# A change to a kernel

A Trainium2 kernel in Tile. Each change is traced through the code before it is run; then its result is given, and at the end why.

## The inputs

From the reference program:

~~~python
D_MODEL = 2048
BATCH = 1
SEQ = 256
DEPTH = 2
N_MIXERS = 2
N_S5_LAYERS = (DEPTH + N_MIXERS - 1) // N_MIXERS
N_ATTN_LAYERS = DEPTH // N_MIXERS
S5_GROUP = 16
S5_GROUPS = D_MODEL // S5_GROUP
S5_STATE = 64
S5_DIRS = 2
S5_DT_MIN = 1e-3
S5_DT_MAX = 1e-1
HEAD_DIM = 64
N_Q_HEADS = D_MODEL // HEAD_DIM
N_KV_HEADS = 4
GQA_GROUP = N_Q_HEADS // N_KV_HEADS
WINDOW = 128
BLOCK = 128
ROPE_THETA = 10000.0
D_FF = 4 * D_MODEL
NORM_EPS = 1e-6
NEG_INF = -1e30
kernel_name = "hybrid_s5_swa_sqrelu_encoder"
~~~

The reference program's inputs, by name, type and shape:

~~~text
x: float32 [1, 256, 2048]
positions: int32 [1, 256]
s5_norm: float32 [1, 2048]
s5_a_re: float32 [1, 2, 128, 64]
s5_a_im: float32 [1, 2, 128, 64]
s5_log_step: float32 [1, 2, 128]
s5_b_re: float32 [1, 2, 128, 64, 16]
s5_b_im: float32 [1, 2, 128, 64, 16]
s5_c_re: float32 [1, 2, 128, 16, 64]
s5_c_im: float32 [1, 2, 128, 16, 64]
s5_d: float32 [1, 2048]
s5_w_glu_a: float32 [1, 2048, 2048]
s5_w_glu_b: float32 [1, 2048, 2048]
attn_norm: float32 [1, 2048]
attn_w_qkv: float32 [1, 2048, 2560]
attn_q_gain: float32 [1, 64]
attn_k_gain: float32 [1, 64]
attn_sink: float32 [1, 32]
attn_w_o: float32 [1, 2048, 2048]
mlp_norm: float32 [2, 2048]
mlp_w_up: float32 [2, 2048, 8192]
mlp_w_down: float32 [2, 8192, 2048]
~~~

## The kernel

This version passes the check below. Parts that the changes do not touch are left out, as marked.

~~~python
import math
from contextlib import ExitStack
import numpy as np
import concourse.bass as bass
import concourse.tile as tile
from concourse import mybir
from concourse.masks import make_identity
F32 = mybir.dt.float32
F32R = mybir.dt.float32r
I32 = mybir.dt.int32
AF = mybir.ActivationFunctionType
ALU = mybir.AluOpType
AX = mybir.AxisListType
P = 128
D = 2048
L = 256
FF = 8192
G = 128
T = 4
NC = L // T
KT = D // P
EPS = 1e-6
KQ = ((1, 2, 3, 0), (0, 1, 2, 3))
NEG = -1e30
HS = ((0, 5, 6, 7, 12, 13, 14, 15, 16), (1, 9, 10, 11, 19, 20, 21, 22, 23))
class Arena:
    def __init__(self, pool, bounds):
        self.pool, self.live = pool, {}
        self.slots = [[lo, hi, None, None] for lo, hi in zip(bounds, bounds[1:])]
    def get(self, name, shape, dtype=F32, top=False, at=None, lo=0):
        size = -(-int(np.prod(shape)) // 32) * 32
        kind = F32R if dtype == F32R else F32
        fits = []
        for s in self.slots:
            regs = sorted(r for r in self.live.values() if s[0] <= r[0] < s[1])
            if regs and s[2] != kind:
                continue
            end = max(s[0], lo)
            for a, b in regs + [(s[1], s[1])]:
                if at is not None:
                    if end <= at and at + size <= a:
                        fits.append((s, at))
                elif a - end >= size:
                    fits.append((s, a - size if top else end))
                end = max(end, b)
        assert fits and name not in self.live, (name, size, at, self.live)
        s, at = fits[-1 if top else 0]
        if s[2] != kind:
            tag = "slot%d" % s[0]
            s[2], s[3] = kind, self.pool.tile([P, s[1] - s[0]], kind, name=tag, tag=tag)
        self.live[name] = (at, at + size)
        at -= s[0]
        v = s[3][:, at:at + int(np.prod(shape))]
        if dtype != kind:
            v = v.bitcast(dtype)
        if len(shape) > 1:
            ax = "abcdef"[:len(shape)]
            v = v.rearrange("p (%s) -> p %s" % (" ".join(ax), " ".join(ax)), **dict(zip(ax, shape)))
        return v
    def free(self, *names):
        for n in names:
            for k in [k for k in self.live if k == n or k.startswith(n + "#")]:
                del self.live[k]
    def ring(self, name, n, shape, dtype=F32, at=None, lo=0):
        size = -(-int(np.prod(shape)) // 32) * 32
        return Ring([self.get("%s#%d" % (name, i), shape, dtype, at=None if at is None else at + i * size, lo=lo)
                     for i in range(n)])
class Ring:
    def __init__(self, tiles):
        self.tiles, self.i = tiles, -1
    def next(self):
        self.i = (self.i + 1) % len(self.tiles)
        return self.tiles[self.i]
class Scope:
    def __init__(self, ar, name, bufs, lo=0):
        self.ar, self.name, self.bufs, self.rings, self.lo = ar, name, bufs, {}, lo
    def reserve(self, name, n, dtype=F32, bufs=None):
        if name not in self.rings:
            self.rings[name] = self.ar.ring(self.name + "." + name, bufs or self.bufs, [n],
                                            F32R if dtype == F32R else F32, lo=self.lo)
    def tile(self, shape, dtype, name, bufs=None):
        n = int(np.prod(shape[1:]))
        self.reserve(name, n, dtype, bufs)
        t = self.rings[name].next()[:, :n]
        if dtype not in (F32, F32R):
            t = t.bitcast(dtype)
        if len(shape) > 2:
            ax = "abcdef"[:len(shape) - 1]
            t = t.rearrange("p (%s) -> p %s" % (" ".join(ax), " ".join(ax)), **dict(zip(ax, shape[1:])))
        return t
    def close(self):
        for n in self.rings:
            self.ar.free(self.name + "." + n)
def interleave(main, *others):
    others = [[g, r, 0.0] for g, r in others]
    for _ in main:
        for o in list(others):
            o[2] += o[1]
            while o[2] >= 1:
                o[2] -= 1
                if next(o[0], o) is o:
                    others.remove(o)
                    break
    for o in others:
        for _ in o[0]:
            pass
def later(g, n):
    for _ in range(n):
        yield
    yield from g
def drain(g):
    for _ in g:
        pass
class Kernel:
    def __init__(self, ctx, tc, d):
        self.ctx, self.tc, self.nc, self.d = ctx, tc, tc.nc, d
        nc = tc.nc
        self.const = ctx.enter_context(tc.tile_pool(name="const", bufs=1))
        self.ps = ctx.enter_context(tc.tile_pool(name="ps", bufs=8, space=bass.MemoryType.PSUM))
        self.dram = ctx.enter_context(tc.tile_pool(name="dram", bufs=8, space=bass.MemoryType.DRAM))
        self.small = ctx.enter_context(tc.tile_pool(name="small", bufs=2))
        self.ident = self.const.tile([P, P], F32, name="ident")
        make_identity(nc, self.ident)
        self.ones = self.const.tile([P, P], F32, name="ones")
        nc.vector.memset(self.ones, 1.0)
        self.ar = Arena(self.const, [0, 7168, 13312, 15360, 19456, 23552, 31744, 39936, 44032, 48128, 49664, 52224])
    def bank(self):
        return self.ps.tile([P, 512], F32, name="bank")
    def rsqrt_steps(self, y, v, n):
        e = self.nc.vector
        hv = self.small.tile([P, n], F32, name="rs_h")
        t = self.small.tile([P, n], F32, name="rs_t")
        e.tensor_scalar(y.bitcast(I32), v.bitcast(I32), -0.5, 1597463007.0, op0=ALU.mult, op1=ALU.add)
        e.tensor_scalar_mul(hv, v, -0.5)
        for _ in range(3):
# ... lines 136 to 143 left out
    def rsqrt(self, y, v, n):
        drain(self.rsqrt_steps(y, v, n))
    def exp_steps(self, out, x, n, pool):
        v = self.nc.vector
        k = pool.tile([P, n], F32, name="ex_k")
        r = pool.tile([P, n], F32, name="ex_r")
        e = pool.tile([P, n], I32, name="ex_e")
        xc = pool.tile([P, n], F32, name="ex_x")
# ... lines 152 to 171 left out
    def sincos_steps(self, s, c, x, n, pool):
        nc, v = self.nc, self.nc.vector
        k = pool.tile([P, n], F32, name="sc_k")
        r = pool.tile([P, n], F32, name="sc_r")
        h = pool.tile([P, n], F32, name="sc_h")
# ... lines 177 to 198 left out
    def sincos(self, *a):
        drain(self.sincos_steps(*a))
    def cmul(self, e, o, a, b, t):
        e.tensor_mul(t[0], a[0], b[0])
        e.tensor_mul(t[1], a[1], b[1])
        e.tensor_sub(o[0], t[0], t[1])
        e.tensor_mul(t[0], a[0], b[1])
        e.tensor_mul(t[1], a[1], b[0])
        e.tensor_add(o[1], t[0], t[1])
    def s5_setup(self):
        nc, d, ar = self.nc, self.d, self.ar
# ... lines 210 to 219 left out
        self.msk = ar.get("msk", [16], at=48128)
        self.dcol = ar.get("dcol", [32], at=48160)
        nc.scalar.dma_start(self.msk, d["dmask"])
        nc.scalar.dma_start(self.dcol, d["dcol"])
        self.u = [ar.get("u%d" % h, [32, 2, NC], at=(39936, 19456)[h]) for h in range(2)]
        self.tab = ar.get("tab", [3, T, G], at=44032)
        self.ta = ar.get("ta", [2, G, 10], at=49664)
        self.lsc = ar.get("lsc", [3, G], at=48320)
        u2 = [ar.get("u2%d" % h, [32, 2, T * 16], at=(15360, 27648)[h]) for h in range(2)]
        sq = ar.get("sq", [64, 16], at=14336)
        tp = Scope(ar, "st", 1, 45952)
        tb = Scope(ar, "sb", 1, 23552)
        rstd = self.small.tile([P, T], F32, name="rstd")
        def norm():
            ss = tp.tile([P, 2, T], F32, name="ss")
            for h in range(2):
                for t in range(T):
                    a.activation(sq[:, :32], xc[:, h, :, t, :], AF.Square, accum_out=ss[:, h, t:t + 1])
                yield
            sps = self.bank()
            for h in range(2):
                pe.matmul(sps[:, :T], lhsT=dd, rhs=ss[:, h], start=(h == 0), stop=(h == 1))
            ms = tp.tile([P, T], F32, name="ms")
            v.tensor_scalar(ms, sps[:, :T], 1.0 / D, EPS, op0=ALU.mult, op1=ALU.add)
            for h in range(2):
                gb = gn[:, h].rearrange("p (g o c) -> p g o c", g=32, o=1).broadcast_to([P, 32, T, 16])
                g.tensor_mul(xc[:, h], xc[:, h], gb)
            self.ms = ms
        def scale(h):
            for t in range(T):
                xb = xc[:, h, :, t, :].rearrange("p g (o c) -> p g o c", o=1).broadcast_to([P, 32, 2, 16])
                o = u2[h].rearrange("p g x (t c) -> p g x t c", t=T)[:, :, :, t, :]
                a.mul(o, xb, rstd[:, t:t + 1])
                yield
        def utrans(h):
            for i in range(0, 32, 4):
                yield
                b = self.bank()
                for j in range(4):
                    pe.transpose(b[:, j * P:(j + 1) * P], u2[h][:, i + j].rearrange("p x c -> p (x c)"), self.ident)
                a.copy(self.u[h][:, i:i + 4].rearrange("p g r c -> p (g r c)"), b)
        def u_scale():
            with self.tc.issue_after(self.evac.ins):
                drain(scale(1))
            ar.free("xc")
        def u_trans(h):
            drain(utrans(h))
            ar.free("u2%d" % h)
        def tables():
            are, aim, lst = prm[:, 0], prm[:, 1], prm[:, 2]
            step, mag, xr, xi, sn, cs = (tp.tile([P, G], F32, name=n) for n in ("step", "mag", "xr", "xi", "sn", "cs"))
            lam = self.lam = tb.tile([P, 2, 5, G], F32, name="lam")
            t2 = self.t2 = tb.tile([P, 2, 5, G], F32, name="t2")
# ... lines 273 to 282 left out
        def powers():
            lam, t2 = self.lam, self.t2
            for o, x, n in ((2, 1, 1), (3, 1, 2)):
                ov, av = lam[:, :, o:o + n], lam[:, :, x:x + n]
                br, bi = (lam[:, i:i + 1, x + n - 1:x + n].broadcast_to([P, 2, n, G]) for i in range(2))
                tv = t2[:, :, 0:n]
                v.tensor_mul(ov, av, br)
                v.tensor_mul(tv, av, bi)
                v.tensor_sub(ov[:, 0], ov[:, 0], tv[:, 1])
                v.tensor_add(ov[:, 1], ov[:, 1], tv[:, 0])
            H = P // 2
            tab = self.tab
            for lo in (0, H):
                s = slice(lo, lo + H)
                lr = lam[s, 0, 0:T] if lo else lam[s, 0, 0:T][:, ::-1]
                li = lam[s, 1, 0:T] if lo else lam[s, 1, 0:T][:, ::-1]
                a.copy(tab[s, 1], lr)
                v.scalar_tensor_tensor(tab[s, 0], lr, -1.0, li, op0=ALU.mult, op1=ALU.subtract)
                v.tensor_sub(tab[s, 2], li, lr)
            a.copy(self.lsc[:, 0], lam[:, 0, 4])
            a.mul(self.lsc[:, 1], lam[:, 1, 4], -1.0)
            a.copy(self.lsc[:, 2], lam[:, 1, 4])
        interleave(tables(), (later(norm(), 12), 0.5))
        drain(self.rsqrt_steps(rstd, self.ms, T))
        drain(scale(0))
        with self.tc.issue_after(self.rs.ins):
            powers()
        ar.free("sq", "gn", "dd")
        def out_tables():
            H = P // 2
# ... lines 313 to 315 left out
            den, nr = (tp.tile([P, G], F32, name=n) for n in ("step", "mag"))
            f = tb.tile([P, 2, G], F32, name="f")
# ... lines 318 to 332 left out
            fl = tb.tile([P, 2, 5, G], F32, name="fl")
            fb = [f[:, i:i + 1].broadcast_to([P, 5, G]) for i in range(2)]
            self.cmul(g, (fl[:, 0], fl[:, 1]), (lam[:, 0], lam[:, 1]), fb, (t2[:, 0], t2[:, 1]))
            yield
            ta = self.ta
            for dr in range(2):
                s = slice(dr * H, (dr + 1) * H)
                fr, fi = (fl[s, i] if dr == 0 else fl[s, i, ::-1] for i in range(2))
                for k, x, src, sg in ((0, 0, fr, 1.0), (0, 1, fi, -1.0), (1, 0, fi, -1.0), (1, 1, fr, -1.0)):
                    o = ta[x * H:(x + 1) * H, k, :, dr * 5:dr * 5 + 5].rearrange("p g s -> p s g")
                    a.mul(o, src, sg)
                    yield
        self.u_trans = u_trans
        return out_tables, u_scale, (tp, tb)
    def s5_a(self, h):
        nc, d = self.nc, self.d
        v, g, a, pe = nc.vector, nc.gpsimd, nc.scalar, nc.tensor
        H = P // 2
        e = v if h == 0 else g
        u, tab = self.u[h], self.tab
        def statein(b, pin):
            for i in range(0, 8, 4):
                bk = self.bank()
                for j in range(4):
                    gl = b * 8 + i + j
                    for ri in range(2):
                        for dr in range(2):
                            uu = u[:, gl // 2, gl % 2, :] if dr == 0 else u[:, gl // 2, gl % 2, ::-1]
                            c = (4 * ri + j) * NC
                            pe.matmul(bk[dr * H:(dr + 1) * H, c:c + NC],
                                      lhsT=pin[:, i + j, ri, dr * H:(dr + 1) * H], rhs=uu, start=True, stop=True)
                o = self.st[h][:, :, :, b * 8 + i:b * 8 + i + 4].rearrange("p k r g -> p r g k")
                self.evac = a.copy(o, bk.rearrange("p (r g k) -> p r g k", r=2, g=4))
        prev = None
        for b in range(8):
            g0 = h * 64 + b * 8
            bc = self.r_bca.next()
            nc.sync.dma_start(bc, d["bca"][h * 8 + b])
            bs = self.r_bs.next()
            e.tensor_add(bs, bc[:, 0], bc[:, 1])
            q = self.r_q.next()
            for k, src in ((0, bc[:, 1]), (1, bs), (2, bc[:, 0])):
                tb = tab[:, k, :, g0:g0 + 8].rearrange("p t (g o) -> p g t o", o=1).broadcast_to([P, 8, T, 16])
                sb = src.rearrange("p g (o c) -> p g o c", o=1).broadcast_to([P, 8, T, 16])
                e.tensor_mul(q[:, :, k], tb, sb)
                yield
            pin = self.r_pin.next()
            for i in range(0, 8, 2):
                bk = self.bank()
                for j in range(2):
                    qf = q[:, i + j].rearrange("p k t c -> p (k t c)")
                    for ri in range(2):
                        pe.transpose(bk[:, (2 * j + ri) * P:(2 * j + ri + 1) * P], qf[:, ri * H:ri * H + P], self.ident)
                po = pin[:, i:i + 2].rearrange("p g r c -> p (g r c)")
                if h == 0 and i == 6:
                    v.tensor_copy(po, bk)
                else:
                    self.evac = a.copy(po, bk)
                yield
            if prev is not None:
                if b == 1:
                    self.u_trans(h)
                    self.st.append(self.ar.get("st%d" % h, [NC, 2, 64], at=(31744, 23552)[h]))
                statein(*prev)
                yield
            prev = (b, pin)
        statein(*prev)
        yield
    def s5_lambda(self):
        self.lb = self.bank()[:, :384].rearrange("p (k g) -> p k g", k=3)
        self.nc.scalar.copy(self.lb, self.lsc)
    def s5_scan(self, h, after=None):
        v = self.nc.vector
        st, y = self.st[h], self.y[h]
        lb = self.lb[:, :, h * 64:(h + 1) * 64]
        lr, li = lb[:, 0:1].broadcast_to([P, 2, 64]), lb[:, 1:3]
        x = self.bank()[:, :128].rearrange("p (r g) -> p r g", r=2)
        for k in range(1, NC):
            with self.tc.issue_after(after.ins) if after and k == 1 else ExitStack():
                v.tensor_mul(x, lr, st[:, k - 1])
                v.tensor_mul(y, li, st[:, k - 1, ::-1])
            v.tensor_add(x, x, st[:, k])
            self.scanned = v.tensor_add(st[:, k], x, y)
            yield
    def s5_expand_steps(self, e, h, b, at):
        nc, d = self.nc, self.d
        g0 = h * 64 + b * 8
        bc = (self.r_bcv if e is nc.vector else self.r_bc).next()
        nc.sync.dma_start(bc, d["cp"][h * 8 + b])
        E = self.ex[h, b] = self.ar.get("E%d%d" % (h, b), [8, 10, 16], at=at)
        w = self.wt[e is nc.gpsimd]
        for dr in range(2):
            o = E[:, :, 5 * dr:5 * dr + 5, :]
            yield
            for k, dst in ((0, o), (1, w)):
                tb = self.ta[:, k, g0:g0 + 8, dr * 5:dr * 5 + 5].rearrange("p g (s o) -> p g s o", o=1).broadcast_to([P, 8, 5, 16])
                cb = bc[:, k, :, dr, :].rearrange("p g (o c) -> p g o c", o=1).broadcast_to([P, 8, 5, 16])
                e.tensor_mul(dst, tb, cb)
            e.tensor_add(o, o, w)
    def s5_expand(self, *a):
        drain(self.s5_expand_steps(*a))
    def s5_kern(self, h, b):
        nc, d = self.nc, self.d
        g = nc.gpsimd
        u = h * 8 + b
        bp = self.r_bp.next()
        nc.sync.dma_start(bp, d["bp"][u])
        E = self.ex[h, b]
        bk = self.bank()
        for j in range(8):
            q, c = j % 4, j // 4 * 160
            nc.tensor.matmul(bk[q * 32:(q + 1) * 32, c:c + 160], lhsT=bp[:, j],
                             rhs=E[:, j].rearrange("p s c -> p (s c)"), start=True, stop=True)
        md = self.r_md.next()
        mb = self.msk.rearrange("p (o c) -> p o c", o=1).broadcast_to([P, 2, 16])
        db = self.dcol[:, u * 2:u * 2 + 2].rearrange("p (g o) -> p g o", o=1).broadcast_to([P, 2, 16])
        g.tensor_mul(md, mb, db)
        kk = self.r_kk.next()
        nc.scalar.copy(kk[:, :, 48:208], bk[:, :320].rearrange("p (g c) -> p g c", g=2))
        if (h, b // 2) not in self.scr:
            self.scr[h, b // 2] = self.dram.tile([32, 4, 2, 512], F32, name="scr")
        scr = self.scr[h, b // 2]
        def finish():
            g.tensor_add(kk[:, :, 48:64], kk[:, :, 48:64], md)
            for q in range(4):
                nc.sync.dma_start(scr[:, q, b % 2], kk[q * 32:(q + 1) * 32].rearrange("p g c -> p (g c)"))
        return finish
    def s5_gather(self, h, m, at):
        tp = self.tp[h, m] = self.ar.get("tp%d%d" % (h, m), [16, 64], at=at)
        scr = self.scr[h, m].rearrange("p q x (s c) -> p (q x s) c", c=256)
        for dr in range(2):
            for s in range(T):
                w = (3 - s if dr == 0 else 12 - s) * 16
                self.nc.sync.dma_start(tp[dr * 64 + s * 16:dr * 64 + s * 16 + 16], scr[dr * 16:dr * 16 + 16, :, w:w + 64])
    def s5_kk(self, *ats):
        r = Ring([self.ar.get("kk#%d" % at, [2, 256], at=at) for at in ats])
        for kk in r.tiles:
            self.nc.gpsimd.memset(kk[:, :, 0:48], 0.0)
            self.nc.gpsimd.memset(kk[:, :, 208:256], 0.0)
        return r
    def s5_shift(self, h, b, eng):
        a = self.nc.scalar
        H = P // 2
        so = self.so[h, b] = self.r_so.next()
        sv = self.st[h][:, :, :, b * 8:(b + 1) * 8].rearrange("p k r g -> p g r k")
        for ri, cp in ((0, a.copy), (1, eng)):
            s = slice(ri * H, (ri + 1) * H)
            cp(so[s, :, 0, 1:NC], sv[0:H, :, ri, 0:NC - 1])
            cp(so[s, :, 1, 0:NC - 1], sv[H:P, :, ri, 0:NC - 1][:, :, ::-1])
    def s5_out(self, h, b):
        pe = self.nc.tensor
        H = P // 2
# ... lines 485 to 506 left out
    def s5_ztrans(self, h, kq):
        z = self.zt[h, kq]
        bk = self.bank()
        for t in range(T):
            self.nc.tensor.transpose(bk[:, t * P:(t + 1) * P], z[:, t], self.ident)
        bv = bk.rearrange("p (t r c) -> p r t c", t=T, r=2)
        o = [self.z[h][:, kq, :, i].rearrange("p r (t c) -> p r t c", t=T) for i in range(2)]
        self.nc.scalar.copy(o[0], bv)
        self.nc.vector.tensor_sub(o[1], bv, o[0].bitcast(F32))
    def wload(self):
        if self.wsrc:
            src = self.wsrc.pop(0)
            if src is None:
                self.wring(D)
                src = self.wsrc.pop(0)
            raw, hi, lo = (r.next() for r in self.wr)
            self.nc.sync.dma_start(raw, src)
            self.nc.scalar.copy(hi, raw)
            e = self.nc.gpsimd if len(self.wsrc) in self.wpool else self.nc.vector
            e.tensor_sub(lo, raw, hi.bitcast(F32))
            self.wq.append((hi, lo))
    def wring(self, n):
        ar = self.ar
        ar.free("wraw", "whi", "wlo")
        at = ((9216, 10240), (13312, 14336, 15360), (16384, 17408, 18432)) if n < D else \
            ((19456, 21504), (7168, 9216, 11264), (13312, 15360, 17408))
        self.wr = [Ring([ar.get("%s#%d" % (m, o), [n], dt, at=o) for o in a])
                   for m, dt, a in zip(("wraw", "whi", "wlo"), (F32, F32R, F32R), at)]
    def wnext(self, ahead=1):
        while len(self.wq) < 1 + ahead and self.wsrc and not (self.wq and self.wsrc[0] is None):
            self.wload()
        return self.wq.pop(0)
    def mm3(self, out, xh, xl, wh, wl, first, last):
        pe = self.nc.tensor
        pe.matmul(out, lhsT=xh, rhs=wh, start=first, stop=False)
        pe.matmul(out, lhsT=xl, rhs=wh, start=False, stop=False)
        pe.matmul(out, lhsT=xh, rhs=wl, start=False, stop=last)
    def norm_begin(self, n):
        self.gain_src = self.d["gains"][n]
        self.act = self.ar.get("act", [KT, 2, L], F32R, at=23552)
        self.ss = self.small.tile([P, 2, 4], F32, name="ss")
    def norm_gain(self, cb):
        gain = self.tmp.tile([P, 512], F32, name="gain")
        self.nc.sync.dma_start(gain, self.gain_src[:, cb * 512:(cb + 1) * 512])
        return gain
    def norm_pre(self, cb, tt, gain, hg):
        nc = self.nc
        r = self.resid[:, tt, cb * 512:(cb + 1) * 512]
        nc.gpsimd.tensor_mul(hg, r, gain)
        sq = self.tmp.tile([P, 512], F32, name="sq")
        nc.scalar.activation(sq, r, AF.Square, accum_out=self.ss[:, tt, cb:cb + 1])
    def norm_post(self, cb, tt, hg):
        nc = self.nc
        bk = self.bank()
        for j in range(4):
            nc.tensor.transpose(bk[:, j * P:(j + 1) * P], hg[:, j * P:(j + 1) * P], self.ident)
        o = self.act[:, cb * 4:(cb + 1) * 4, :, tt * P:(tt + 1) * P]
        bv = bk.rearrange("p (k c) -> p k c", k=4)
        nc.scalar.copy(o[:, :, 0], bv)
        nc.vector.tensor_sub(o[:, :, 1], bv, o[:, :, 0].bitcast(F32))
    def norm_end(self, tt):
        nc = self.nc
        if tt == 0:
            self.rstd = self.small.tile([P, 2], F32, name="rstd")
        ms = self.small.tile([P, 1], F32, name="ms")
        nc.vector.reduce_sum(ms, self.ss[:, tt, :], axis=AX.X)
        nc.vector.tensor_scalar(ms, ms, 1.0 / D, EPS, op0=ALU.mult, op1=ALU.add)
        self.rsqrt(self.rstd[:, tt:tt + 1], ms, 1)
    def rstd_row(self, rb):
        nc = self.nc
        bk = self.bank()
        for tt in range(2):
            dg = self.small.tile([P, P], F32, name="dg")
            nc.vector.tensor_scalar_mul(dg, self.ident, self.rstd[:, tt:tt + 1])
            nc.tensor.matmul(bk[:, tt * P:(tt + 1) * P], lhsT=self.ones, rhs=dg, start=True, stop=True)
        nc.vector.tensor_copy(rb, bk[:, :L])
    def zk(self, kt):
        return self.z[kt // 8][:, KQ[kt // 8][(kt % 8) // 2], kt % 2]
    def glu_mm(self, bk, kts):
        n = 1
        for i, kt in enumerate(kts):
            if i % n == 0:
                wh, wl = self.wnext()
                n = wh.shape[1] // 1024
                wh, wl = (w.rearrange("p (n x c) -> p n x c", n=n, x=2) for w in (wh, wl))
            for tt in range(2):
                xh, xl = (self.zk(kt)[:, j, tt * P:(tt + 1) * P] for j in range(2))
                for x in range(2):
                    self.mm3(bk[tt][x], xh, xl, wh[:, i % n, x], wl[:, i % n, x], kt == kts[0], kt == kts[-1])
            yield
    def glu_banks(self):
        return [[self.bank() for _ in range(2)] for _ in range(2)]
# ... lines 599 to 615 left out
    def glu_post(self, cb, bk):
# ... lines 617 to 620 left out
        for tt in range(2):
# ... lines 622 to 627 left out
            sg = self.tmp.tile([P, 512], F32, name="sq")
            nc.scalar.activation(sg, yb, AF.Sigmoid)
            y = self.tmp.tile([P, 512], F32, name="hg")
# ... lines 631 to 638 left out
    def glu_rest(self):
        post = None
        for cb in range(4):
            bk = self.glu_banks() if cb else self.bk0
            mm = self.glu_mm(bk, range(8, KT)) if cb else self.mm0
            if post is None:
                drain(mm)
            else:
                next(mm)
                interleave(mm, (post, 0.7))
            post = self.glu_post(cb, bk)
        return post
    def mlp(self, nxt, fin):
        nc, ar = self.nc, self.ar
# ... lines 653 to 655 left out
        rb = pool.tile([P, L], F32, name="rb", bufs=1)
        hTs = [ar.get("hT#%d" % i, [n, L], at=o) for i, (n, o) in enumerate(((32, 31744), (16, 39936), (16, 44032)))]
        def hT(kt):
            return hTs[0][:, kt] if kt < 32 else hTs[kt // 16 - 1][:, kt % 16]
        act = self.act
        def up_mm(bk, wh, wl, kts):
            for kt in kts:
                pe.matmul(bk, lhsT=wh[:, kt], rhs=act[:, kt].rearrange("p x c -> p (x c)"), start=(kt == 0), stop=False)
                pe.matmul(bk[:, :L], lhsT=wl[:, kt], rhs=act[:, kt, 0], start=False, stop=(kt == KT - 1))
        def up_post(fb, bk):
            t = pool.tile([P, L], F32, name="up_t")
            nc.scalar.copy(t, bk[:, L:])
            s = pool.tile([P, L], F32, name="up_s")
            nc.vector.tensor_add(s, bk[:, :L], t)
            nc.vector.scalar_tensor_tensor(s, s, 0.0, rb, op0=ALU.max, op1=ALU.mult)
            nc.scalar.activation(hT(fb), s, AF.Square)
        def wup():
            return (w.rearrange("p (k c) -> p k c", k=KT) for w in self.wnext())
# ... lines 674 to 698 left out
        NK = FF // P
        def split(kt):
            hh = pool.tile([P, L], F32R, name="hh", bufs=3)
            hl = pool.tile([P, L], F32R, name="hl", bufs=3)
            nc.scalar.copy(hh, hT(kt))
            nc.vector.tensor_sub(hl, hT(kt), hh.bitcast(F32))
            return hh, hl
        def down(kt, tt, hh, hl, wh, wl):
            ts = slice(tt * P, (tt + 1) * P)
            for x, w in ((hh, wh), (hl, wh), (hh, wl)):
                for cb in range(4):
                    pe.matmul(bks[tt][cb], lhsT=x[:, ts], rhs=w[:, cb * 512:(cb + 1) * 512],
                              start=(kt == 0 and w is wh and x is hh), stop=(kt == NK - 1 and w is wl))
# ... lines 712 to 715 left out
        bks = [[self.bank() for _ in range(4)] for _ in range(2)]
# ... lines 717 to 731 left out
        def end(tt):
            for cb in range(4):
                cs = slice(cb * 512, (cb + 1) * 512)
                gain = None if last else self.norm_gain(cb)
                nc.vector.tensor_add(self.resid[:, tt, cs], self.resid[:, tt, cs], bks[tt][cb])
                if last:
                    nc.sync.dma_start(self.d["out"][:, tt, cs], self.resid[:, tt, cs])
                else:
                    self.norm_pre(cb, tt, gain, hx[:, tt, cb])
            if not last:
                self.norm_end(tt)
        def post(tt):
            for cb in range(4):
                self.norm_post(cb, tt, hx[:, tt, cb])
                yield
# ... lines 747 to 756 left out
    def attn(self, fin):
        pool = Scope(self.ar, "at", 2, 39936)
        fin = self.attn_(pool, fin)
        pool.close()
        self.ar.free("aT")
        return fin
    def attn_setup(self, pool):
        nc, d, v = self.nc, self.d, self.nc.vector
        pos = pool.tile([P, 2], I32, name="pos", bufs=1)
        fr = pool.tile([P, 32], F32, name="fr", bufs=1)
        gq = pool.tile([P, 2, 64], F32, name="gq", bufs=1)
        self.bias = pool.tile([P, 2, L], F32, name="bias", bufs=1)
        self.sink = pool.tile([P, 32], F32, name="sink", bufs=1)
        for t, n in ((pos, "pos"), (fr, "freq"), (gq, "qkg"), (self.bias, "band"), (self.sink, "sink")):
            nc.gpsimd.dma_start(t, d[n])
        pf = pool.tile([P, 2], F32, name="pf", bufs=1)
        v.tensor_copy(pf, pos)
        self.ropeA = pool.tile([P, 2, 2, 64], F32, name="ropeA", bufs=1)
        self.ropeB = pool.tile([P, 2, 2, 64], F32, name="ropeB", bufs=1)
        ang = pool.tile([P, 2, 32], F32, name="ang", bufs=1)
        sn = pool.tile([P, 64], F32, name="sn", bufs=1)
        cs = pool.tile([P, 64], F32, name="cs", bufs=1)
# ... lines 779 to 788 left out
    def rope(self, pool, src, n, x, tt):
        v = self.nc.vector
        t1 = pool.tile([P, n, 2, 32], F32, name="rp_a") if n == 8 else self.tmp.tile([P, n, 2, 32], F32, name="gain")
        t2 = pool.tile([P, n, 2, 32], F32, name="rp_b", bufs=1) if n == 8 else self.tmp.tile([P, n, 2, 32], F32, name="sq")
        sv = src.rearrange("p (n s c) -> p n s c", n=n, s=2)
        A = self.ropeA[:, x, tt].rearrange("p (o s c) -> p o s c", o=1, s=2).broadcast_to([P, n, 2, 32])
        B = self.ropeB[:, x, tt].rearrange("p (o s c) -> p o s c", o=1, s=2).broadcast_to([P, n, 2, 32])
        v.tensor_mul(t1, sv, A)
        v.tensor_mul(t2, sv[:, :, ::-1], B)
        self.nc.gpsimd.tensor_add(t1, t1, t2)
        return t1.rearrange("p n s c -> p (n s c)")
    def head_r(self, pool, src, n, tt, scale, name):
        nc, v = self.nc, self.nc.vector
        sq = self.tmp.tile([P, 512], F32, name="sq")
        nc.scalar.activation(sq[:, :n * 64], src, AF.Square, scale=self.rstd[:, tt:tt + 1])
        ms = self.small.tile([P, n], F32, name="hms")
        v.reduce_sum(ms, sq[:, :n * 64].rearrange("p (n c) -> p n c", n=n), axis=AX.X)
        v.tensor_scalar(ms, ms, 1.0 / 64, EPS, op0=ALU.mult, op1=ALU.add)
        r = pool.tile([P, n], F32, name=name)
        self.rsqrt(r, ms, n)
        v.tensor_scalar(r, r, self.rstd[:, tt:tt + 1], scale, op0=ALU.mult, op1=ALU.mult)
        return r
    def attn_head(self, pool, g, banks):
        nc, v, a, pe = self.nc, self.nc.vector, self.nc.scalar, self.nc.tensor
        kT, vt = self.kT, self.vt
        def stages(tt):
            s = {}
            def rot():
                s["r"] = self.head_r(pool, banks[tt], 8, tt, 0.125, "r8")
                s["q"] = self.rope(pool, banks[tt], 8, 0, tt)
            def turn():
                bk = self.bank()
                for j in range(4):
                    pe.transpose(bk[:, j * P:(j + 1) * P], s["q"][:, j * P:(j + 1) * P], self.ident)
                s["qT"] = pool.tile([P, 4, P], F32, name="qT")
                a.copy(s["qT"].rearrange("p h c -> p (h c)"), bk)
                s["sm"] = pool.tile([P, 8, L], F32, name="sm")
                s["mx"] = self.small.tile([P, 8], F32, name="mx")
            def scores(hq):
                bks = [self.bank() for _ in range(2)]
                for i in range(2):
                    for j in range(2):
                        c = slice(j * 64, (j + 1) * 64)
                        pe.matmul(bks[j][:, i * L:(i + 1) * L], lhsT=s["qT"][c, 2 * hq + i], rhs=kT[c, g], start=True, stop=True)
                for i in range(2):
                    for j in range(2):
                        h = 2 * (2 * hq + i) + j
                        v.tensor_tensor_reduce(out=s["sm"][:, h], in0=bks[j][:, i * L:(i + 1) * L], in1=self.bias[:, tt],
                                               scale=1.0, scalar=-3.0e38, op0=ALU.add, op1=ALU.max, accum_out=s["mx"][:, h:h + 1])
            def soft():
                mx, sm = s["mx"], s["sm"]
                snk = self.sink[:, g * 8:(g + 1) * 8]
                nm = self.small.tile([P, 8], F32, name="nm")
                es = self.small.tile([P, 8], F32, name="es")
                den = self.small.tile([P, 8], F32, name="den")
# ... lines 844 to 854 left out
            def flip(hp):
                bk = self.bank()
                for j in range(2):
                    for kt in range(2):
                        pe.transpose(bk[:, (2 * j + kt) * P:(2 * j + kt + 1) * P], s["sm"][:, 2 * hp + j, kt * P:(kt + 1) * P], self.ident)
                pT = s["pT", hp] = pool.tile([P, 2, 2, P], F32, name="pT")
                a.copy(pT.rearrange("p a b c -> p (a b c)"), bk)
            def mix(hp):
                if hp == 0:
                    s["ob"] = self.bank()
                for j in range(2):
                    for kt in range(2):
                        pe.matmul(s["ob"][j * 64:(j + 1) * 64, hp * P:(hp + 1) * P], lhsT=vt[:, kt, g * 64:(g + 1) * 64],
                                  rhs=s["pT", hp][:, j, kt], start=(kt == 0), stop=(kt == 1))
                if hp == 3:
                    o = self.aT[:, g * 4:(g + 1) * 4, :, tt * P:(tt + 1) * P]
                    ov = s["ob"].rearrange("p (h c) -> p h c", h=4)
                    a.copy(o[:, :, 0], ov)
                    v.tensor_sub(o[:, :, 1], ov, o[:, :, 0].bitcast(F32))
# ... lines 874 to 876 left out
    def proj(self, x, bk, kts, k0, kn):
        for kg in kts:
            wh, wl = (w.rearrange("p (k c) -> p k c", k=4) for w in self.wnext())
            for k in range(4):
                self.proj_tile(x, bk, kg, wh, wl, (0, 1), k0, kn, (k,))
                yield
    def proj_tile(self, x, bk, kg, wh, wl, tts, k0, kn, ks=range(4)):
        for k in ks:
            kt = kg * 4 + k
            for tt in tts:
                xh, xl = (x[:, kt, i, tt * P:(tt + 1) * P] for i in range(2))
                self.mm3(bk[tt], xh, xl, wh[:, k], wl[:, k], kt == k0, kt == kn)
    def attn_(self, pool, fin):
# ... lines 890 to 892 left out
        self.kT = pool.tile([P, 4, L], F32, name="kT", bufs=1)
        self.vt = pool.tile([P, 2, L], F32, name="vt", bufs=1)
        bk = [self.bank() for _ in range(2)]
# ... lines 896 to 912 left out
        for tt in range(2):
            kb = bk[tt][:, :L]
            r = self.head_r(pool, kb, 4, tt, 1.0, "rk")
            kn = self.tmp.tile([P, 4, 64], F32, name="hg")
            v.tensor_mul(kn, kb.rearrange("p (n c) -> p n c", n=4), r.rearrange("p (n o) -> p n o", o=1).broadcast_to([P, 4, 64]))
            a.mul(self.vt[:, tt], bk[tt][:, L:], self.rstd[:, tt:tt + 1])
            k4 = self.rope(pool, kn.rearrange("p n c -> p (n c)"), 4, 1, tt)
            kd = pool.tile([P, 4, 2, 64], F32, name="pT")
# ... lines 921 to 923 left out
        def keys(tt):
            b = self.bank()
            for j in range(4):
                pe.transpose(b[:, j * P:(j + 1) * P], kr[tt][:, j].rearrange("p a c -> p (a c)"), self.ident)
            a.copy(self.kT[:, :, tt * P:(tt + 1) * P], b.rearrange("p (g c) -> p g c", g=4))
        ob = {}
        def mains():
            for g in range(4):
                bk = [self.bank() for _ in range(2)]
                yield from self.proj(self.act, bk, range(4), 0, KT - 1)
                st[g] = self.attn_head(pool, g, bk)
            for cb in range(2):
                ob[cb] = [self.bank() for _ in range(2)]
            for cb in range(2):
                yield from self.proj(self.aT, ob[cb], range(3), 0, KT - 1)
        st = {}
        for i, _ in enumerate(mains()):
            if i in (1, 2):
                keys(i - 1)
            for tt in range(2):
                for k, at in enumerate(HS[tt]):
                    g, r = divmod(i - 16 - at, 16)
                    if r == 0 and 0 <= g < 4:
                        st[g][tt][k]()
        self.ar.free("act")
        self.norm_begin(2)
        def fin(cb):
            gain = self.norm_gain(cb)
            hg = []
            for tt in range(2):
                cs = slice(cb * 512, (cb + 1) * 512)
                v.tensor_add(self.resid[:, tt, cs], self.resid[:, tt, cs], ob[cb][tt])
                hg.append(self.tmp.tile([P, 512], F32, name="hg"))
                self.norm_pre(cb, tt, gain, hg[tt])
                yield
            for tt in range(2):
                self.norm_post(cb, tt, hg[tt])
                yield
        def fins(*cbs):
            for cb in cbs:
                yield from fin(cb)
        for cb in range(2):
            drain(self.proj(self.aT, ob[cb], (3,), 0, KT - 1))
        for cb in range(2, 4):
            ob[cb] = [self.bank() for _ in range(2)]
            interleave(self.proj(self.aT, ob[cb], range(4), 0, KT - 1), (fins(0, 1) if cb == 2 else fins(2), 0.15))
        return fins(3)
    def run(self):
        nc, d, ar = self.nc, self.d, self.ar
# ... lines 973 to 975 left out
                     + [d["wqkv"][c, k] for c in range(5) for k in range(4)]
                     + [d["wo"][c, k] for c in range(2) for k in range(3)] + [d["wo"][c, 3] for c in range(2)]
                     + [d["wo"][c, k] for c in range(2, 4) for k in range(4)]
                     + [d["wup"][1, b] for b in range(64)] + [d["wdn"][1, b] for b in range(64)])
        v, g = nc.vector, nc.gpsimd
        v, g = nc.vector, nc.gpsimd
        out_tables, u_scale, tmps = self.s5_setup()
        self.ex, self.tp, self.so, self.zt, self.scr = {}, {}, {}, {}, {}
        self.r_md = ar.ring("md", 2, [2, 16], at=48192)
        self.r_q = ar.ring("q", 2, [8, 3, T, 16], at=4096)
        self.r_pin = ar.ring("pin", 2, [8, 2, P], at=7168)
        self.r_bca = ar.ring("bca", 2, [2, 8, 16], at=11264)
        self.r_bs = ar.ring("bs", 2, [8, 16], at=11776)
        self.r_bc = ar.ring("bc", 1, [2, 8, 2, 16], at=12032)
        self.wt = [ar.get("wt#0", [8, 5, 16], at=12544), ar.get("wt#1", [8, 5, 16], at=48960)]
        self.st = []
        self.y = [ar.get("y#%d" % h, [2, 64], at=48704 + 128 * h) for h in range(2)]
        self.s5_lambda()
        interleave(self.s5_a(0), (out_tables(), 0.2))
        u_scale()
        for t in tmps:
            t.close()
        ar.free("prm")
        self.r_bcv = ar.ring("bcv", 1, [2, 8, 2, 16], at=45568)
        self.r_bp = Ring([ar.get("bp#%d" % at, [8, 32], at=at) for at in (15104, 47872)])
        self.r_kk = self.s5_kk(14592, 47360)
        self.s5_expand(g, 0, 1, 13312)
        def fills(*units):
            for b, at in units:
                yield from self.s5_expand_steps(v, 0, b, at)
        interleave(self.s5_scan(0), (fills((0, 17920), (6, 15360), (7, 16640), (5, 2560)), 0.3))
        last = self.scanned
        def pool():
            for b, at in ((2, 46080), (3, 0), (4, 1280)):
                yield from self.s5_expand_steps(g, 0, b, at)
        def kerns():
            for b in (0, 1, 6, 7, 2, 5, 3):
                finish = self.s5_kern(0, b)
                yield
                finish()
        interleave(self.s5_a(1), (pool(), 0.14), (later(kerns(), 2), 0.11))
        ar.free("bca", "bs", "q", "pin", "tab", "bcv", "wt#0")
        self.s5_kern(0, 4)()
        for m in (1, 2, 3, 0):
            self.s5_gather(0, m, 7168 + 1024 * m)
        ar.free("kk", "bp", "bc")
        self.r_bc = ar.ring("bc", 1, [2, 8, 2, 16], at=12544)
        self.r_bp = ar.ring("bp", 1, [8, 32], at=13056)
        self.r_kk = self.s5_kk(6656)
        self.s5_expand(g, 1, 7, 11264)
        self.s5_kern(1, 7)()
        scan = self.s5_scan(1, last)
        def sc(n):
            for _ in range(n):
                next(scan, None)
        self.r_so = ar.ring("so", 2, [8, 2, NC], at=4096)
        self.r_z = ar.ring("zt", 1, [T, P], at=6144)
        for so in self.r_so.tiles:
            g.memset(so[:, :, 0, 0:1], 0.0)
            g.memset(so[:, :, 1, NC - 1:NC], 0.0)
        prev = None
        for i, b in enumerate((2, 3, 4, 5, 6, 7, 0, 1)):
# ... lines 1038 to 1040 left out
            if i == 1:
                self.z = [ar.get("z0", [4, 2, 2, L], F32R, at=44032)]
                self.s5_expand(g, 1, 6, 0)
            elif i == 3:
# ... lines 1045 to 1050 left out
        self.s5_ztrans(0, prev)
        ar.free("st0", "u0")
        self.r_kk.tiles += self.s5_kk(39168).tiles
        for b, at in ((3, 37888), (0, 39936), (1, 41216), (2, 42496)):
# ... lines 1055 to 1057 left out
        def glu(n, m=2):
            for _ in range(n):
                next(ge, None)
                sc(m)
        def kern(b):
            finish = self.s5_kern(1, b)
            glu(1)
            finish()
# ... lines 1066 to 1078 left out
        for b in range(8):
# ... lines 1080 to 1084 left out
            if b == 2:
                self.z.append(ar.get("z1", [4, 2, 2, L], F32R, at=39936))
            if b % 2 == 0 and b:
                self.s5_ztrans(1, b // 2 - 1)
        self.s5_ztrans(1, 3)
        ar.free("st1", "u1", "bc", "bp", "wt", "so", "zt", "y", "ta", "lsc", "msk", "dcol", "md", "kk")
        drain(ge)
        self.resid = ar.get("resid", [2, D], at=0)
        nc.scalar.dma_start(self.resid, d["xt"])
        self.tmp = Scope(ar, "tm", 2, 4096)
# ... lines 1095 to 1101 left out
DD = np.ascontiguousarray(np.tile(np.eye(H2, dtype=np.float32), (2, 2)))
DMASK = np.tile(np.concatenate([np.eye(16, dtype=np.float32), np.zeros((16, 16), np.float32)]), (4, 1))
GPERM = (np.arange(2)[:, None, None] * 64 + np.arange(2)[None, None, :] * 32 + np.arange(32)[None, :, None]).reshape(-1)
def lay_s5(x, s5_norm, s5_a_re, s5_a_im, s5_log_step, s5_b_re, s5_b_im, s5_c_re, s5_c_im, s5_d, **_):
    c = np.ascontiguousarray
    def gp(t):
        return t[:, GPERM].transpose(0, 2, 1).reshape(P, G)
    lst = np.broadcast_to(s5_log_step[0][:, :, None], (2, G, H2))
    prm = np.stack([gp(s5_a_re[0]), gp(s5_a_im[0]), gp(lst)], axis=1)
    B = [t[0][:, GPERM] for t in (s5_b_re, s5_b_im)]
    C = [t[0][:, GPERM] for t in (s5_c_re, s5_c_im)]
    bca = np.stack([t.transpose(0, 2, 1, 3).reshape(P, 16, 8, 16).transpose(1, 0, 2, 3) for t in B], axis=2)
# ... lines 1114 to 1133 left out
    def blocks(w, k):
        w = w.reshape(KT // k, k, P, -1, 512).transpose(3, 0, 2, 1, 4)
        return w
# ... lines 1137 to 1147 left out
TOK = 4 * (np.arange(L) % NC) + np.arange(L) // NC
FREQ = (np.float32(10000.0) ** (-np.arange(32, dtype=np.float32) * np.float32(2.0) / np.float32(64))).astype(np.float32)
BAND = np.ascontiguousarray(
    np.where(np.abs(TOK[:, None] - TOK[None, :]) <= 128, 0.0, NEG).astype(np.float32).reshape(2, P, L).transpose(1, 0, 2))
def kernel(**inputs):
# ... lines 1153 to 1157 left out
    d = {k: nc.dram_tensor("in_" + k, t.shape, mybir.dt.from_np(t.dtype), kind="ExternalInput").ap()
         for k, t in arrays.items()}
    d["out"] = nc.dram_tensor("out", (P, 2, D), F32, kind="ExternalOutput").ap()
# ... lines 1161 to 1168 left out
~~~

## The check

Each version is built for the chip and then run in the instruction-level simulator with its race detector on. The run must end, and the outputs must be finite and agree with the reference within bounds. A version can fail by a data race, a semaphore race, a deadlock, NaN or inf, wrong values, a read of memory that it has not written, or a refusal by the build. The simulator fills memory that was never written with NaN and refuses most reads of bytes that still belong to an earlier tile. Tile gives a tile its slot at its first write; tiles of one tag take their slots in the order in which the code first writes them, while other ready work may be reordered; a deadlock over slots is found when the kernel is built. The race detector takes semaphore waits and drains, with what follows from them, as order. Queue order serves between TensorE's matmuls and transposes, except in the row-tile case below; on another engine it does not order a compute instruction's write after an earlier compute instruction's read, whatever the distance. It also counts as data races, when nothing orders them, two engines on one PSUM bank and 32-partition quadrant, reads included; two matmuls from different row tiles of one tiling mode into one bank and quadrant; and two Pool instructions in which different Q7 cores both read or both write the same 16 partitions, the cores being counted from each operand's start partition. A wait on an engine's compute instruction covers its earlier compute instructions. Most reads of SBUF or PSUM bytes last written under another tensor's name are refused, padding included.

## Change 1, to the kernel above

~~~diff
--- before.py
+++ after.py
@@ -23,6 +23,8 @@
 KQ = ((1, 2, 3, 0), (0, 1, 2, 3))
 NEG = -1e30
 HS = ((0, 5, 6, 7, 12, 13, 14, 15, 16), (1, 9, 10, 11, 19, 20, 21, 22, 23))
+FA0 = ()
+FA1 = ()
 class Arena:
     def __init__(self, pool, bounds):
         self.pool, self.live = pool, {}
@@ -296,9 +298,9 @@
                 s = slice(lo, lo + H)
                 lr = lam[s, 0, 0:T] if lo else lam[s, 0, 0:T][:, ::-1]
                 li = lam[s, 1, 0:T] if lo else lam[s, 1, 0:T][:, ::-1]
-                a.copy(tab[s, 1], lr)
-                v.scalar_tensor_tensor(tab[s, 0], lr, -1.0, li, op0=ALU.mult, op1=ALU.subtract)
-                v.tensor_sub(tab[s, 2], li, lr)
+                a.copy(tab[s, 0], lr)
+                v.tensor_copy(tab[s, 1], li)
+                a.mul(tab[s, 2], li, -1.0)
             a.copy(self.lsc[:, 0], lam[:, 0, 4])
             a.mul(self.lsc[:, 1], lam[:, 1, 4], -1.0)
             a.copy(self.lsc[:, 2], lam[:, 1, 4])
@@ -348,7 +350,7 @@
         nc, d = self.nc, self.d
         v, g, a, pe = nc.vector, nc.gpsimd, nc.scalar, nc.tensor
         H = P // 2
-        e = v if h == 0 else g
+        e, fold = (v, FA0) if h == 0 else (g, FA1)
         u, tab = self.u[h], self.tab
         def statein(b, pin):
             for i in range(0, 8, 4):
@@ -357,10 +359,11 @@
                     gl = b * 8 + i + j
                     for ri in range(2):
                         for dr in range(2):
-                            uu = u[:, gl // 2, gl % 2, :] if dr == 0 else u[:, gl // 2, gl % 2, ::-1]
+                            s = slice(ri * H, (ri + 1) * H)
+                            uu = u[s, gl // 2, gl % 2, :] if dr == 0 else u[s, gl // 2, gl % 2, ::-1]
                             c = (4 * ri + j) * NC
                             pe.matmul(bk[dr * H:(dr + 1) * H, c:c + NC],
-                                      lhsT=pin[:, i + j, ri, dr * H:(dr + 1) * H], rhs=uu, start=True, stop=True)
+                                      lhsT=pin[s, i + j, dr * H:(dr + 1) * H], rhs=uu, start=True, stop=True)
                 o = self.st[h][:, :, :, b * 8 + i:b * 8 + i + 4].rearrange("p k r g -> p r g k")
                 self.evac = a.copy(o, bk.rearrange("p (r g k) -> p r g k", r=2, g=4))
         prev = None
@@ -368,26 +371,28 @@
             g0 = h * 64 + b * 8
             bc = self.r_bca.next()
             nc.sync.dma_start(bc, d["bca"][h * 8 + b])
-            bs = self.r_bs.next()
-            e.tensor_add(bs, bc[:, 0], bc[:, 1])
-            q = self.r_q.next()
-            for k, src in ((0, bc[:, 1]), (1, bs), (2, bc[:, 0])):
-                tb = tab[:, k, :, g0:g0 + 8].rearrange("p t (g o) -> p g t o", o=1).broadcast_to([P, 8, T, 16])
-                sb = src.rearrange("p g (o c) -> p g o c", o=1).broadcast_to([P, 8, T, 16])
-                e.tensor_mul(q[:, :, k], tb, sb)
-                yield
+            q = [self.r_q.next() for _ in range(2)]
+            for x in range(2):
+                for ri in range(2):
+                    k = 0 if x == 0 else 2 - ri
+                    tb = tab[:, k, :, g0:g0 + 8].rearrange("p t (g o) -> p g t o", o=1).broadcast_to([P, 8, T, 16])
+                    sb = bc[:, ri ^ x].rearrange("p g (o c) -> p g o c", o=1).broadcast_to([P, 8, T, 16])
+                    e.tensor_mul(q[x][:, :, ri], tb, sb)
+                    yield
+            if b in fold:
+                e.tensor_add(q[0], q[0], q[1])
             pin = self.r_pin.next()
-            for i in range(0, 8, 2):
+            for i in range(0, 8, 4):
                 bk = self.bank()
-                for j in range(2):
-                    qf = q[:, i + j].rearrange("p k t c -> p (k t c)")
-                    for ri in range(2):
-                        pe.transpose(bk[:, (2 * j + ri) * P:(2 * j + ri + 1) * P], qf[:, ri * H:ri * H + P], self.ident)
-                po = pin[:, i:i + 2].rearrange("p g r c -> p (g r c)")
-                if h == 0 and i == 6:
-                    v.tensor_copy(po, bk)
-                else:
-                    self.evac = a.copy(po, bk)
+                for j in range(4):
+                    o = bk[:, j * P:(j + 1) * P]
+                    q0, q1 = (t[:, i + j].rearrange("p r t c -> p (r t c)") for t in q)
+                    if b in fold:
+                        pe.transpose(o, q0, self.ident)
+                    else:
+                        pe.matmul(o, lhsT=q0, rhs=self.ident, start=True, stop=False)
+                        pe.matmul(o, lhsT=q1, rhs=self.ident, start=False, stop=True)
+                self.evac = a.copy(pin[:, i:i + 4].rearrange("p g c -> p (g c)"), bk)
                 yield
             if prev is not None:
                 if b == 1:
@@ -982,10 +987,9 @@
         out_tables, u_scale, tmps = self.s5_setup()
         self.ex, self.tp, self.so, self.zt, self.scr = {}, {}, {}, {}, {}
         self.r_md = ar.ring("md", 2, [2, 16], at=48192)
-        self.r_q = ar.ring("q", 2, [8, 3, T, 16], at=4096)
-        self.r_pin = ar.ring("pin", 2, [8, 2, P], at=7168)
+        self.r_q = Ring([ar.get("q#%d" % at, [8, 2, T, 16], at=at) for at in (4096, 5120, 6144, 7168)])
+        self.r_pin = ar.ring("pin", 2, [8, P], at=8192)
         self.r_bca = ar.ring("bca", 2, [2, 8, 16], at=11264)
-        self.r_bs = ar.ring("bs", 2, [8, 16], at=11776)
         self.r_bc = ar.ring("bc", 1, [2, 8, 2, 16], at=12032)
         self.wt = [ar.get("wt#0", [8, 5, 16], at=12544), ar.get("wt#1", [8, 5, 16], at=48960)]
         self.st = []
@@ -1014,7 +1018,7 @@
                 yield
                 finish()
         interleave(self.s5_a(1), (pool(), 0.14), (later(kerns(), 2), 0.11))
-        ar.free("bca", "bs", "q", "pin", "tab", "bcv", "wt#0")
+        ar.free("bca", "q", "pin", "tab", "bcv", "wt#0")
         self.s5_kern(0, 4)()
         for m in (1, 2, 3, 0):
             self.s5_gather(0, m, 7168 + 1024 * m)
~~~

### Trace

1. The diff, hunk by hunk.
- Hunk 1: adds `FA0 = ()`, `FA1 = ()`.
- Hunk 2 (`powers`): `tab[s,0]=lr`, `tab[s,1]=li`, `tab[s,2]=-li`; shape `[3,T,G]` unchanged.
- Hunk 3: `fold` is `FA0` or `FA1`.
- Hunk 4 (`statein`): `lhsT` and `rhs` are sliced to partitions `s = ri*64..ri*64+64`; output `bk[dr*H:(dr+1)*H, c:c+NC]` of tag `bank` unchanged.
- Hunk 5 (`s5_a` loop): `bs` is removed; two `q` buffers `[8,2,T,16]` per trip, four multiplies; the transposes become pairs of accumulating matmuls against `ident`; one ScalarE copy per bank into `pin`.
- Hunk 6 (`run`): `q` becomes four buffers at 4096, 5120, 6144, 7168; `pin` becomes `[8,P]` at 8192; ring `bs` is dropped.
- Hunk 7: `"bs"` leaves `ar.free`.

2. Fold. `b in fold` is false for every `b`, both tuples being empty. The `e.tensor_add(q[0], q[0], q[1])` and `pe.transpose(o, q0, ...)` lines are never issued.

3. Arena placement. Each `q` holds 8·2·4·16 = 1024 words: 4096–5120, 5120–6144, 6144–7168 in slot [0,7168), and 7168–8192 in slot [7168,13312). `pin` holds 8·128 = 1024 words: 8192–9216 and 9216–10240. `bca` starts at 11264. The old `q` (2·1536) covered 4096–7168 and the old `pin` (2·2048) covered 7168–11264, so the new buffers lie inside words that the same `get` position already found free. No buffer straddles the bound 7168. `ar.free("q")` matches `q#4096` and the others through `k.startswith(n + "#")`, which releases 7168–10240 before `s5_gather(0, m, 7168 + 1024 * m)`. All these buffers are views of the tiles `slot0` and `slot7168`, so no new tensor name appears.

4. Tables and multiplies. `k = 0 if x == 0 else 2 - ri`, source `bc[:, ri ^ x]`, where `bca` stacks re then im of B:
- x=0, ri=0: `lr·Br`; x=0, ri=1: `lr·Bi`.
- x=1, ri=0: `tab[2]·bc[1] = -li·Bi`; x=1, ri=1: `tab[1]·bc[0] = li·Br`.
The sum `q0+q1` is `lr·Br - li·Bi` for ri=0 and `lr·Bi + li·Br` for ri=1.
The old code gave q0 = -(lr+li)·Bi, q1 = lr·(Br+Bi), q2 = (li-lr)·Br, with ri=0 contracting q0|q1 and ri=1 contracting q1|q2 over 128 rows. q0+q1 = lr·Br - li·Bi and q1+q2 = lr·Bi + li·Br. The two forms agree. `v.tensor_copy(tab[s, 1], li)` has one SBUF input on the same partitions as its output. All four halves of `q[0]`, `q[1]` are written before the matmuls read them.

5. Ring reuse. Trip b=0 takes `q` buffers 0,1; b=1 takes 2,3; b=2 takes 0,1 again; b=7 takes 2,3. The TensorE reads of trip b are traced before the writes of trip b+2, and Tile derives the write-after-read wait from that history. `pin`: b=0 writes buffer 0, b=1 writes buffer 1 and then calls `statein(0, pin0)`, b=2 overwrites buffer 0 after that call in trace order. The last `statein(*prev)` reads buffer 1, written at b=7.

6. Accumulating transposes. `pe.matmul(o, lhsT=q0, rhs=self.ident, start=True, stop=False)` followed by `q1` with `start=False`. `q0` is `[128, 128]` (2·4·16), so `o = q0.T + q1.T`, with partitions (r t c) and columns the state index p. Do four groups in one bank clear each other's bits? For j=0 the group on columns 0–127 opens and closes; j=1 then starts on 128–255. The Trainium skill, page "PSUM — Partial Sum Buffer", states that a first matmul clears the written-bits of the bank but not its data, so finished columns keep their sums. No two groups are open at once. All eight matmuls contract 128 rows from partition 0, one row tile. The bank is fully written (4·128 = 512) before `a.copy(pin[:, i:i + 4]..., bk)`. The removed `v.tensor_copy(po, bk)` took only its own waits with it; ScalarE now does that copy under a Tile wait on TensorE.

7. Values in `statein`. `pin[s, i+j, dr*H:(dr+1)*H]` is `[64, 64]`: rows (t c) of component `ri`, columns the states of direction `dr`. `u[s, ...]` needs the same (t c) data on both partition halves. `scale` writes `u2` through `broadcast_to([P, 32, 2, 16])` over `x`, and `utrans` transposes `(x c)` onto partitions, so partitions 0–63 and 64–127 hold identical data. Both operands start at the same partition, 0 or 64, which is a legal row position. The numbers are correct.

8. Row tiles in `statein`. One `bk = self.bank()` serves all 16 matmuls of an `i`. With NC = 64, trip j=0:
- ri=0, dr=0: operands from partition 0, output partitions 0–63, columns 0–63.
- ri=0, dr=1: operands from partition 0, output partitions 64–127, columns 0–63.
- ri=1, dr=0: operands from partition 64, output partitions 0–63, columns 256–319.
- ri=1, dr=1: operands from partition 64, output partitions 64–127, columns 256–319.
Trip j=1 returns to operands from partition 0, columns 64–127; trip j=3 ends on columns 448–511. The Trainium skill, page "TensorE: Matmul & The Clock Gate", states that the operands' start partition picks the row tile and the output's start partition the column tile, and that matmuls in distinct row groups run concurrently. All are 64×64 tiles, one tiling mode. The first and third matmul are row tiles 0 and 64, both writing quadrants 0 and 1 of the same bank.

Does anything order them? Both are TensorE instructions with no other engine's instruction between them; Tile gives two TensorE instructions queue order only, and here the columns are disjoint besides. The evacuation `a.copy(o, bk...)` comes after all 16. The Trainium skill, page "PSUM — Partial Sum Buffer", states that different row tiles may not access one bank at once, that software has to synchronise them, and that different addresses in one bank and quadrant still collide. The check counts this pair as a data race. The old code contracted all 128 rows, a single row tile. For contrast, `scores` slices `c = slice(j * 64, (j + 1) * 64)` and sends each `j` to its own `bks[j]`; the new `statein` has no such split.

9. Remaining places. Yields per trip change from 3+4 to 4+2 (plus the one after `statein`), which shifts the interleaving of `out_tables`, `pool` and `kerns`; `interleave` drains whatever remains at the end. The parts of `out_tables` and `tables` that are left out are not judged. `s5_a` takes fewer banks per trip (2 instead of 4 for `pin`), which eases pressure on the eight slots, of which `self.lb` holds one. `self.evac` is still set before `u_scale` uses it.

10. Weighing. Placement, table algebra, ring reuse and accumulation flags close in steps 3 to 7, and no printed operand breaks a hardware rule at build. The one fault is step 8: from the first `statein`, at h=0, b=1, matmuls from row tiles 0 and 64 write the same bank and quadrants with only queue order between them, on every schedule. The forecast is a PSUM bank conflict reported as a data race.

Verdict before the run: it fails with a data race (chance of passing: 6 in 100).

### Result

The version failed with a data race.

~~~text
PsumBankConflict: PSUM bank conflict (core 0): PE WRITE(bank_305) and the earlier PE WRITE(bank_305) both use PSUM bank 4, partitions 0-31, and nothing orders them: the earlier instruction is PE instruction #67 and engine PE is only synchronized with PE instructions through #42. PSUM collision: two Tensor Engine matmuls from different row tiles (stationary operands at SBUF partitions 0 and 64, tiling mode 64x64) write the same PSUM bank quadrant (partitions 0-63 and 0-63) without ordering. The PE array runs different row tiles of one tiling mode concurrently; on trn2 this is NRT error 1004 (PSUM_COLLISION) at 4 or more fp32 columns per matmul and silently wrong sums at 1-2 columns.
Prior Instruction I-306 :  PE Matmult wait:S[Activation_49]>=32 out=[dt.float32@bank_305_set:[[512, 64], [1, 64]]] in=[dt.float32@slot39936_84_set:[[4096, 64], [1, 64]], dt.float32@slot7168_184_set+1024:[[6144, 64], [1, 64]]] start_tensor_calc=True stop_tensor_calc=True tile_size=(64, 64) tile_position=(0, 0) 
Current Instruction I-308 :  PE Matmult out=[dt.float32@bank_305_set+256:[[512, 64], [1, 64]]] in=[dt.float32@slot39936_84_set+262144:[[4096, 64], [1, 64]], dt.float32@slot7168_184_set+394240:[[6144, 64], [1, 64]]] start_tensor_calc=True stop_tensor_calc=True tile_size=(64, 64) tile_position=(64, 0) 
~~~

## Trying a fix

Step 8 found it: I-306 (ri=0, operands at partition 0, columns 0–63) and I-308 (ri=1, partition 64, byte 1024 on, elements 256–319) share bank_305, PSUM bank 4, through the new `s` slices. Each `ri` needs its own bank, since queue order does not order row tiles.

~~~diff
--- before.py
+++ after.py
@@ -354,17 +354,16 @@
         u, tab = self.u[h], self.tab
         def statein(b, pin):
-            for i in range(0, 8, 4):
+            for ri in range(2):
+                s = slice(ri * H, (ri + 1) * H)
                 bk = self.bank()
-                for j in range(4):
-                    gl = b * 8 + i + j
-                    for ri in range(2):
-                        for dr in range(2):
-                            s = slice(ri * H, (ri + 1) * H)
-                            uu = u[s, gl // 2, gl % 2, :] if dr == 0 else u[s, gl // 2, gl % 2, ::-1]
-                            c = (4 * ri + j) * NC
-                            pe.matmul(bk[dr * H:(dr + 1) * H, c:c + NC],
-                                      lhsT=pin[s, i + j, dr * H:(dr + 1) * H], rhs=uu, start=True, stop=True)
-                o = self.st[h][:, :, :, b * 8 + i:b * 8 + i + 4].rearrange("p k r g -> p r g k")
-                self.evac = a.copy(o, bk.rearrange("p (r g k) -> p r g k", r=2, g=4))
+                for j in range(8):
+                    gl = b * 8 + j
+                    for dr in range(2):
+                        uu = u[s, gl // 2, gl % 2, :] if dr == 0 else u[s, gl // 2, gl % 2, ::-1]
+                        c = j * NC
+                        pe.matmul(bk[dr * H:(dr + 1) * H, c:c + NC],
+                                  lhsT=pin[s, j, dr * H:(dr + 1) * H], rhs=uu, start=True, stop=True)
+                o = self.st[h][:, :, ri, b * 8:b * 8 + 8].rearrange("p k g -> p g k")
+                self.evac = a.copy(o, bk.rearrange("p (g k) -> p g k", g=8))
         prev = None
         for b in range(8):
~~~

Each bank now receives 16 matmuls of one row tile, eight groups of 64 columns filling all 512, and one ScalarE copy into its own `ri` plane of `st`. Two banks per `statein` remain, so slot demand does not grow. Reuse of a bank waits for that copy. The remaining risk is a second fault behind the first, in the changed interleaving or the reused buffers; steps 3 to 7 hold, so a pass is likely. Chance of passing: 88 in 100.

The patched version passed the check.

The pass confirms that separate banks for the two `ri` cure the fault, with all other hunks of change 1 in place; the patched version was not run on a chip. The patch gives up alternating `ri` within a group and copying after four groups. The forecast's "steps 3 to 7 hold" is false for one clause of step 3: `"q"` frees 4096–8192, not 7168–10240. No other printed place needs mending.

## Why change 1 failed

The deciding rule stands in the message and in the PSUM page cited in step 8: different row tiles must not use one bank at once, and software has to keep them apart. Before the change every matmul of `statein` contracted all 128 rows, a single row tile, where queue order suffices. A chip would be harmed: that page reports error 1004 from 4 fp32 columns per matmul, and these write 64 (not run on a chip).

The trace in hindsight. The forecast of the trace was right, by the right cause; step 8 decided it.

Step 3 has one false clause: after `ar.free("q")` it says "which releases 7168–10240". The name `"q"` frees 4096–8192; 8192–10240 is freed by `"pin"` in the same call. The conclusion stands.

The patched version keeps the operand slices, the tables, the arena placement and the accumulating matmul pairs, and it passed, so the check found no fault in what steps 4 to 7 cover or in the shifted interleaving of step 9. The trace named no second fault, and none showed.

To carry over. When a change shortens a matmul's contraction by slicing `lhsT` and `rhs` to different start partitions, list for each matmul its row tile, PSUM bank and output quadrants. Two row tiles of one tiling mode that share a bank and quadrant with only queue order between them collide, even on disjoint columns.
